# A change to a kernel

A Trainium2 kernel in raw Bass. Each change is traced through the code before it is run; then its result is given, and at the end why.

## The inputs

From the reference program:

~~~python
D_MODEL = 1024
BATCH = 1
SEQ = 1024
DEPTH = 1
D_FF = 2816
GLA_HEADS = 4
GLA_DK = D_MODEL // 2
GLA_DV = D_MODEL
GLA_HK = GLA_DK // GLA_HEADS
GLA_HV = GLA_DV // GLA_HEADS
GLA_GATE_RANK = 16
GLA_GATE_NORMALIZER = 16.0
GLA_CHUNK = 64
CONV_DIM = D_MODEL
CONV_WIDTH = 31
SPLIT_SIZES = (GLA_DK, GLA_DK, GLA_DV, GLA_GATE_RANK, GLA_DV, 2 * CONV_DIM, 2 * D_MODEL)
SPLIT_POINTS = tuple(int(s) for s in np.cumsum(SPLIT_SIZES)[:-1])
MIX_IN_WIDTH = int(sum(SPLIT_SIZES))
EPS = 1e-6
kernel_name = "hybrid_gla_conformer_conv_macaron"
_drawn_inputs = setup_inputs
def setup_inputs(seed: int = 0) -> dict:
    key = jax.random.key(seed)
    ks = jax.random.split(key, 24)
    f32 = jnp.float32
    L = DEPTH
    def nrm(k, shape, scale):
        return jax.random.normal(k, shape, f32) * scale
    def gain(k, shape):
        return 1.0 + 0.05 * jax.random.normal(k, shape, f32)
    return {
        "x": jax.random.normal(ks[0], (BATCH, SEQ, D_MODEL), f32),
        "ffn1_pre_g": gain(ks[1], (L, D_MODEL)),
        "ffn1_w_in": nrm(ks[2], (L, D_MODEL, 2 * D_FF), D_MODEL ** -0.5),
        "ffn1_w_out": nrm(ks[3], (L, D_FF, D_MODEL), D_FF ** -0.5),
        "ffn1_post_g": gain(ks[4], (L, D_MODEL)),
        "mix_pre_g": gain(ks[5], (L, D_MODEL)),
        "w_mix_in": nrm(ks[6], (L, D_MODEL, MIX_IN_WIDTH), D_MODEL ** -0.5),
        "gla_w_gate_up": nrm(ks[7], (L, GLA_GATE_RANK, GLA_DK), GLA_GATE_RANK ** -0.5),
        "gla_b_gate": nrm(ks[8], (L, GLA_DK), 0.1),
        "gla_norm_g": gain(ks[9], (L, GLA_HV)),
        "gla_w_proj": nrm(ks[10], (L, GLA_DV, D_MODEL), GLA_DV ** -0.5),
        "conv_dw_w": nrm(ks[11], (L, CONV_WIDTH, CONV_DIM), CONV_WIDTH ** -0.5),
        "conv_dw_b": nrm(ks[12], (L, CONV_DIM), 0.02),
        "conv_ln_g": gain(ks[13], (L, CONV_DIM)),
        "conv_ln_b": nrm(ks[14], (L, CONV_DIM), 0.02),
        "conv_w_proj": nrm(ks[15], (L, CONV_DIM, D_MODEL), CONV_DIM ** -0.5),
        "w_mix_out": nrm(ks[16], (L, D_MODEL, D_MODEL), D_MODEL ** -0.5),
        "mix_post_g": gain(ks[17], (L, D_MODEL)),
        "ffn2_pre_g": gain(ks[18], (L, D_MODEL)),
        "ffn2_w_in": nrm(ks[19], (L, D_MODEL, 2 * D_FF), D_MODEL ** -0.5),
        "ffn2_w_out": nrm(ks[20], (L, D_FF, D_MODEL), D_FF ** -0.5),
        "ffn2_post_g": gain(ks[21], (L, D_MODEL)),
    }
def setup_inputs(seed=0):
    import zlib
    import numpy as np
    out = dict(_drawn_inputs(seed))
    spreads = {}
    factors = {'conv_dw_b': 2.878, 'conv_ln_b': 5.617, 'ffn2_post_g': 3.473}
    for name, (base, spread) in spreads.items():
        noise = np.random.default_rng([zlib.crc32(name.encode()), seed]).standard_normal(out[name].shape)
        drawn = base * np.exp(spread * noise) if base else spread * noise
        out[name] = __import__('jax').numpy.asarray(drawn.astype(out[name].dtype))
    for name, factor in factors.items():
        out[name] = (out[name] * factor).astype(out[name].dtype)
    return out
~~~

## The kernel

This version passes the check below. Parts that the changes do not touch are left out, as marked.

~~~python
import concourse.bass as bass
from concourse import mybir
from contextlib import ExitStack
D, SEQ, DFF = 1024, 1024, 2816
HEADS, DK, DV, RANK = 4, 128, 256, 16
TAPS = 31
EPS = 1e-6
P = 128
KT = D // P
TT = SEQ // P
HALF = SEQ // 2
FB = DFF // P
C_Q, C_K, C_V = 0, HEADS * DK, 2 * HEADS * DK
C_LR = C_V + HEADS * DV
# ... lines 15 to 22 left out
S_GP = S_HEAD + 8 * HEADS
# ... lines 24 to 27 left out
U_GP = U_HEAD + 16 * HEADS
# ... lines 29 to 33 left out
G_LN = G_HEAD + 16 * HEADS
# ... lines 35 to 88 left out
def raw_landed(n, l):
    count = lambda x: 1 if OUT_RAW[out_step(x)[0]] is None else 2
# ... lines 91 to 97 left out
CPLACE = [0, 1, 2, 5, 6, 7, 3, 4]
# ... lines 99 to 116 left out
def build(nc, x, ffn1_w_in, ffn1_w_out, ffn1_post_g, w_mix_in, gla_w_gate_up, gla_w_proj, conv_w_proj,
# ... lines 118 to 136 left out
    c_d = scratch("c_d", (KT, P, SEQ))
    m_d = scratch("m_d", (KT, P, SEQ))
    f_d = scratch("f_d", (NM, P, 8, HALF))
    with ctx:
# ... lines 141 to 199 left out
        ub = at("ub", 176, [P, 2, SEQ + TAPS - 1])
        c_out = at("c_out", 184.25, [P, SEQ])
# ... lines 202 to 205 left out
        CB = at("CB", 144, [P, KT, SEQ])
# ... lines 207 to 214 left out
        cw = at("cw", 205.75, [P, 8 * TAPS])
# ... lines 216 to 222 left out
        PG = nc.alloc_psum_tensor("PG", [P, 2, 1024], F32)
        GL, CACC = PG[:, 0, :], PG[:, 1, :]
# ... lines 225 to 279 left out
        o_sq, o_rs, pool_mul, conv_step, conv_free, ot_stored = [sem(n) for n in (
            "o_sq", "o_rs", "pool_mul", "conv_step", "conv_free", "ot_stored")]
        gate_stored = [sem("gate_stored0"), sem("gate_stored1")]
        c_stored = [sem("c_stored0"), sem("c_stored1")]
        ot_full = [sem("ot_full0"), sem("ot_full1")]
        ot_lo, ct_lo, c_early, c_late, c_sum = [sem(n) for n in ("ot_lo", "ct_lo", "c_early", "c_late", "c_sum")]
        m_ready, centred, sq_ready, sq_sum, rs_ready, diag_ready, scaled, c_act, mm_t = [sem(n) for n in (
            "m_ready", "centred", "sq_ready", "sq_sum", "rs_ready", "diag_ready", "scaled", "c_act", "mm_t")]
        gt_full = [sem("gt_full0"), sem("gt_full1")]
# ... lines 289 to 294 left out
        def _(sp):
# ... lines 296 to 388 left out
            def step_load(n, l, ov):
# ... lines 390 to 398 left out
                sp.wait_ge(stored, 16 * (NM * n + m + 1) + (O_EXTRA if stored is o_stored else 0))
                sp.dma_start(f_raw[:, r, 0, :], f_d[m, :, form, :]).then_inc(f_full[r], 16)
                if OUT_RAW[name] is not None:
# ... lines 402 to 425 left out
            sp.dma_start(W0[:, 0, 0:4, :], w1v[:, 0:4, 0:P]).then_inc(w0_in, 16)
            load_xt(0, 0)
            load_xt(0, 1)
            sp.dma_start(W0[:, 0, 4:8, :], w1v[:, 4:8, 0:P]).then_inc(gate_full[0], 16)
            load_xt(0, 2)
            load_xt(0, 3)
            sp.dma_start(W0[:, 1, :, :], w1v[:, :, ds(DFF, P)]).then_inc(up_full[0], 16)
            load_xt(0, 4)
            sp.dma_start(ident[:, :], ident_c).then_inc(ident_in, 16)
            for part in range(len(XT_PARTS[1])):
                load_xt(1, part)
            gate_raw(1, w1v, 1)
            up_raw(1, w1v, 1)
            pair_raw(0, 2, 0, w1v)
            sp.dma_start(cw[:, :], taps_c).then_inc(taps_in, 16)
            sp.dma_start(masks[:, :, :], masks_c).then_inc(mask_in, 16)
            hidden_phase(0, w1v, o1v)
            out_phase(0, o1v, 0, ffn1_post_g, xv, x1_d, x_stored)
            def head(h, first):
                s = S_HEAD + 8 * h
                par = [(S_HEAD + j) % 2 for j in range(8)]
                if first:
                    two_blocks(s + J_QK, par[J_QK], wmv, C_Q + h * DK, wmv, C_K + h * DK)
                    sp.wait_ge(g_done, G_N1B + 4)
                else:
                    one_block(s + J_OG0, par[J_OG0], wmv, C_OG + h * DV)
                    one_block(s + J_OG1, par[J_OG1], wmv, C_OG + h * DV + P)
                    sp.wait_ge(g_done, G_HEAD + 16 * h - 15)
                for part in range(2):
                    sp.dma_start(wgu[part * RANK:(part + 1) * RANK, :], gla_w_gate_up[0, :, ds(h * DK, DK)])\
                        .then_inc(wgu_full, 16)
                if not first:
                    store_c(h - 1, 0)
                    two_blocks(s + J_QK, par[J_QK], wmv, C_Q + h * DK, wmv, C_K + h * DK)
                wide(s + J_V, par[J_V], wmv, C_V + h * DV)
                if not first:
                    for d in range(2):
                        store_ot(h - 1, d)
                two_blocks(s + J_CA, par[J_CA], wmv, C_UA + 2 * h * P, wmv, C_UB + 2 * h * P)
                two_blocks(s + J_CB, par[J_CB], wmv, C_UA + (2 * h + 1) * P, wmv, C_UB + (2 * h + 1) * P)
                if not first:
                    store_c(h - 1, 1)
                for a, j in ((0, J_G0), (1, J_G1)):
                    two_blocks(s + j, par[j], wmv, C_GA + (2 * h + a) * P, wmv, C_GB + (2 * h + a) * P)
            def store_ot(h, d):
                sp.wait_ge(g_free[d], G_HEAD // 2 + 8 * h + 8)
                sp.dma_start(ot_d[ds(2 * h + d, 1), :, :].rearrange("a p t -> p (a t)"), ot_out[:, :])\
                    .then_inc(ot_stored, 16)
            def store_c(h, a):
                sp.wait_ge(conv_free, 2 + 2 * h + a + 1)
                sp.dma_start(c_d[ds(2 * h + a, 1), :, :].rearrange("a p t -> p (a t)"), c_out[:, :])\
                    .then_inc(c_stored[a], 16)
            head(0, True)
            with sp.Fori(1, HEADS) as h:
                head(h, False)
            wide(S_GP, S_GP % 2, wgv, 0)
            wide(S_GP + 1, (S_GP + 1) % 2, wgv, 2 * P)
            sp.wait_ge(ot_stored, 32 * (HEADS - 1))
            sp.wait_ge(g_done, G_HEAD + 16 * (HEADS - 1) + H_DIAG + 1)
            store_c(HEADS - 1, 0)
            for half in range(2):
                for k in range(OT_EARLY):
                    sp.dma_start(OTF[half][k][:, :], ot_d[k, :, half * HALF:(half + 1) * HALF]).then_inc(ot_full[half], 16)
            sp.wait_ge(g_done, G_HEAD + 16 * (HEADS - 1) + H_O + 2)
            for a in range(2):
                sp.wait_ge(c_stored[a], 16 * (HEADS - 1))
# ... lines 492 to 501 stand in the diff
                sp.dma_start(gt[:, n % 2, :, :],
                             gate_d[which, f:f + 2, :, half * HALF:(half + 1) * HALF].rearrange("a p t -> p a t"))\
                    .then_inc(gt_full[n % 2], 16)
            for n in range(8):
                if 2 <= n < 4:
                    sp.wait_ge(m_ready, n - 1)
# ... lines 508 to 517 stand in the diff
            for i in range(4):
                for half in range(2):
                    n = 2 * i + half
                    if n < 2:
                        sp.wait_ge(m_stored[half], 64)
                    else:
                        sp.wait_ge(mm_t, n - 1)
                    gates(n, 1)
                    sp.dma_start(mt[:, half, :, :],
                                 m_d[2 * i:2 * i + 2, :, half * HALF:(half + 1) * HALF].rearrange("a p t -> p a t"))\
                        .then_inc(mt_full[half], 16)
                s = S_CP + i + 1
                if i == 0:
                    sp.wait_ge(sq_sum, KT - 1)
                    oraw(0)
                    oraw(1)
                elif i < 3:
                    wide(s, s % 2, wcv, (i + 1) * 2 * P)
            oraw(2)
            sp.wait_ge(mm_t, 7)
            residual(1, x1_d, 0)
            sp.wait_ge(mm_t, 8)
            oraw(3)
            post_gain(1, mix_post_g)
            oraw(4)
            residual(1, x1_d, 1)
            oraw(5)
            residual(1, x1_d, 2)
            oraw(6)
            pre_gain(ffn2_pre_g)
            oraw(7)
            gate_raw(0, w2v, 0)
            up_raw(0, w2v, 0)
            gate_raw(1, w2v, 1)
            up_raw(1, w2v, 1)
            for t in range(TT):
                store_x(1, x2_d, x_stored, t)
                if t + 3 < TT:
                    residual(1, x1_d, t + 3)
            hidden_phase(1, w2v, o2v)
            for t in range(TT):
                sp.wait_ge(x_stored[t], 32)
            out_phase(1, o2v, 2, ffn2_post_g, x2_d, outv, [out_stored] * TT)
            sp.wait_ge(out_stored, 16 * TT)
        @block.tensor
        def _(pe):
            def dense(dst, hi, lo, xh, xl, ks=range(KT), ready=None, halfway=None):
                for n, k in enumerate(ks):
                    if halfway and n == KT // 2:
                        halfway()
                    if ready and n in ready:
                        pe.wait_ge(*ready[n])
                    pe.matmul(dst, hi(k), xh(k), start=(n == 0), stop=False)
                    pe.matmul(dst, hi(k), xl(k), start=False, stop=False)
                    last = pe.matmul(dst, lo(k), xh(k), start=False, stop=(n == KT - 1))
                return last
            def unit(u, p, s, par, half, nblk, ready=None, ks=range(KT), halfway=None):
                pe.wait_ge(w_lo, s + 1)
                if not (isinstance(u, int) and u == 0):
                    pe.wait_ge(unit_free[p], u)
                tok = slice(half * HALF, (half + 1) * HALF)
                for b in range(nblk):
                    col = slice(b * P, (b + 1) * P)
                    last = dense(PU[:, p, b, :], lambda k: w_h[:, par, k, col], lambda k: w_l[:, par, k, col],
                                 lambda k: XH[:, k, tok], lambda k: XL[:, k, tok], ks, None if b else ready, halfway and halfway[b])
                last.then_inc(unit_done, 1)
# ... lines 584 to 657 left out
            def product(n, name, j, par, slot=None, fills=None):
# ... lines 659 to 676 left out
                for k in range(4):
                    if fills is not None:
# ... lines 679 to 722 left out
            def raw_block(up, half, bank, spread=None):
                dst = BANK[bank][0]
                for k in range(KT):
                    if spread is not None and k == (6 if spread else 4):
# ... lines 727 to 808 left out
            def out_phase(n):
                def block(dst, s, t, first, final):
                    tok = slice(t * P, (t + 1) * P)
                    pe.matmul(dst, f_h[s][:, 0, tok], f_h[s][:, 1, :], start=first, stop=False)
# ... lines 813 to 852 left out
            def head(h, first):
# ... lines 854 to 910 left out
                if first:
# ... lines 912 to 947 left out
                diagonal()
                hu(J_G0, 0)
                states(0)
                hu(J_G0, 1)
                states(1)
                hu(J_G1, 0)
                outputs(0)
                hu(J_G1, 1)
                outputs(1)
            def out_transposes(h, d):
                n = H_OT + d - 1
                g_wait(n % 2, G_HEAD // 2 + 8 * h + n // 2 + 1)
                for c in range(TT):
                    last = pe.transpose(GL[:, c * P:(c + 1) * P], ON[:, c, d * P:(d + 1) * P], ident[:, :])
                last.then_inc(g_done, 1)
            head(0, True)
            with pe.Fori(1, HEADS) as h:
                head(h, False)
            def gp(e, half, halfway=None):
                unit(U_GP // 2 + e, half, S_GP + e, (S_GP + e) % 2, half, 2, None, GP_KS, halfway)
            def gp_part(half, b, ks, order=None):
                tok = slice(half * HALF, (half + 1) * HALF)
                col = slice(b * P, (b + 1) * P)
                par = S_GP % 2
                for n, k in enumerate(ks):
                    if order is not None:
                        pe.wait_ge(ot_lo, order + n + 1)
                    dst = PU[:, half, b, :]
                    pe.matmul(dst, w_h[:, par, k, col], XH[:, k, tok], start=(k == 0), stop=False)
                    pe.matmul(dst, w_h[:, par, k, col], XL[:, k, tok], start=False, stop=False)
                    last = pe.matmul(dst, w_l[:, par, k, col], XH[:, k, tok], start=False, stop=(k == KT - 1))
                return last
            early = range(OT_EARLY)
            pe.wait_ge(w_lo, S_GP + 1)
            pe.wait_ge(unit_free[0], U_GP // 2)
            gp_part(0, 0, early, 0)
            gp_part(0, 1, early)
            pe.wait_ge(unit_free[1], U_GP // 2)
            gp_part(1, 0, early, OT_EARLY)
            out_transposes(HEADS - 1, 0)
            gp_part(1, 1, early)
            out_transposes(HEADS - 1, 1)
            for n, k in enumerate(range(OT_EARLY, KT)):
                for half in range(2):
                    gp_part(half, 0, (k,), 2 * OT_EARLY + 2 * n + half)
                    last = gp_part(half, 1, (k,))
                    if k == KT - 1:
                        last.then_inc(unit_done, 1)
            def mean():
                pe.wait_ge(c_sum, KT - 1)
                for half in range(2):
                    g_wait(half, G_LN // 2)
                    pe.matmul(PG[:, half, 0:512], ones_m[:, :], vr[:, half, :], start=True, stop=True).then_inc(g_done, 1)
            def variance():
                pe.wait_ge(sq_sum, KT - 1)
                g_wait(0, G_LN // 2 + 1)
                for c in range(TT):
                    last = pe.matmul(PG[:, 0, c:c + 1], vr[:, c // 4, (c % 4) * P:(c % 4 + 1) * P], ones_m[:, 0:1],
                                     start=True, stop=True)
                last.then_inc(g_done, 1)
            def rows():
                pe.wait_ge(diag_ready, 1)
                g_wait(1, G_LN // 2 + 1)
                for half in range(2):
                    last = pe.matmul(PG[:, 1, half * 512:(half + 1) * 512], ones_m[:, :], vr[:, half, :],
# ... lines 1013 to 1020 stand in the diff
            gp(3, 1)
            for i in range(4):
                for half in range(2):
                    ready = {n: (ct_lo, 8 * half + n + 1) for n in range(KT)} if i == 0 else None
                    unit(U_CP // 2 + i, half, S_CP + i, (S_CP + i) % 2, half, 2, ready, CT_KS)
            mix_out()
            hidden_phase(1)
            out_phase(1)
        @block.scalar
        def _(act):
            A = act.activation
            def hi(par, full, used, nblk=2):
                act.wait_ge(raw_full[par], full)
                if used is not None:
                    act.wait_ge(unit_done, used)
                A(w_h[:, par, :, 0:nblk * P], w_raw[:, par, :, 0:nblk * P], ACT.Copy).then_inc(w_hi, 1)
            def full(s, turns):
                return 32 * (s // 2 + 1) + 32 * turns
            def ohi(n):
                k = OUT_KS[n]
                act.wait_ge(o_full[n % 2], 16 * (n // 2 + 1))
                if k == 0:
                    act.wait_ge(w_lo, S_CP + 3)
                elif k == 5:
                    act.wait_ge(w_lo, S_CP + 4)
                elif k == 6:
                    act.wait_ge(mm_t, 8)
                elif k == 7:
                    act.wait_ge(h_lo, 8)
                else:
                    act.wait_ge(unit_done, U_END)
                A(o_h[k][:, :], o_raw[:, n % 2, :], ACT.Copy).then_inc(o_hi, 1)
            def facc(t):
                return FACC[:, t * D:(t + 1) * D]
            squares = [0, 0, 0]
            def square(t, kind, junk):
                for n, done in zip(squares, (sq1, sq2, sq_half)):
                    if n:
                        act.wait_ge(done, n)
                squares[kind] += 1
                A(junk, facc(t).rearrange("p (a n) -> p a n", a=2), ACT.Square, accum_out=st[:, 12 * kind + t % 4:12 * kind + t % 4 + 1])\
                    .then_inc((sq1, sq2)[kind], 1)
            def half_square(t, c, q, kind, col):
                for n, done in zip(squares, (sq1, sq2, sq_half)):
                    if n:
                        act.wait_ge(done, n)
                squares[kind] += 1
                f = t * D + c * HALF
                A(junk[q][:, 0, :], FACC[:, f:f + HALF], ACT.Square, scale=1.0 / 16, accum_out=st[:, col:col + 1])\
                    .then_inc((sq1, sq2, sq_half)[kind], 1)
            def square_early(n, q, t):
                act.wait_ge(o_drained, N_DRAIN * n + DRAINED["P3"] + t - 3)
                half_square(t, 1, q, 2, 24 + t % 4)
            def square1(t, q, *ready):
                act.wait_ge(*ready)
                if t >= 4:
                    act.wait_ge(rs1, 8 * q + t - 3)
                square(t, 0, junk[q])
            def square2(t, p0, buf):
                act.wait_ge(x_new, p0 - 8 + t + 1)
                if t >= 4:
                    act.wait_ge(rs2, p0 - 8 + t - 3)
                square(t, 1, buf)
            def scale(t, p0):
                act.wait_ge(x_stored[t], 2 * p0)
# ... lines 1086 to 1098 left out
            def form(n, name, j, par, slot=None, freed=None):
# ... lines 1100 to 1107 left out
                if freed is not None:
                    act.wait_ge(p_done, freed)
                A(ws[:, SLOTS.index(slot or name), 0, :, :], form_source(name, par), ACT.Copy).then_inc(form_hi, 1)
            def front_forms(n, first, last):
                for name, j, slot, freed in FRONT_W[first:last]:
# ... lines 1113 to 1316 left out
            def head(h, first, final):
                u0 = U_HEAD + 16 * h
                g0 = G_HEAD + 16 * h
                def ahead(j, nblk=2):
                    s = S_HEAD + j + 1
                    used = u0 + 2 * j
                    if first and j == J_OG1:
# ... lines 1324 to 1333 left out
                def exps(first, last):
                    for m in range(first, last):
                        act.wait_ge(d_ready, 8 * h + m + 1)
                        A(R[:, m % 3, :], R[:, m % 3, :], ACT.Exp, scale=1.0 / 16).then_inc(e_ready, 1)
                if first:
# ... lines 1339 to 1369 left out
                if not first:
# ... lines 1371 to 1427 left out
            with act.Fori(1, HEADS - 1) as h:
                head(h, False, False)
            head(HEADS - 1, False, True)
# ... lines 1431 to 1446 left out
            for half in range(2):
                act.wait_ge(unit_done, U_GP + half + 1)
                act.wait_ge(gate_stored[half], 32 * HEADS)
# ... lines 1450 to 1455 left out
            for k in range(KT):
# ... lines 1457 to 1461 left out
                if k == 0:
                    A(vr[:, :, :].rearrange("p a n -> p (a n)"), CB[:, CPLACE[0], :], ACT.Square).then_inc(sq_ready, 1)
# ... lines 1464 to 1466 left out
                A(sq[:, k % 2, :], CB[:, CPLACE[k], :], ACT.Square).then_inc(sq_ready, 1)
# ... lines 1468 to 1470 left out
            for k in range(KT):
# ... lines 1472 to 1475 left out
                c = CB[:, CPLACE[k], :]
                A(c, c, ACT.Silu, scale=cols[:, V_LG + k:V_LG + k + 1],
                  bias=cols[:, V_LB + k:V_LB + k + 1]).then_inc(c_act, 1)
            for half in range(2):
                act.wait_ge(unit_done, U_CP - 1 + half)
                for k in CT_KS:
                    act.wait_ge(c_act, k + 1)
                    A(XH[:, k, half * HALF:(half + 1) * HALF], CB[:, CPLACE[k], half * HALF:(half + 1) * HALF],
# ... lines 1484 to 1516 left out
        def _(dve):
            TT_, STT, TS = dve.tensor_tensor, dve.scalar_tensor_tensor, dve.tensor_scalar
            posts = [0]
            def post(t, q):
# ... lines 1521 to 1526 left out
                if t in POOL_TILES:
                    dve.wait_ge(pre_mul, multiplied(q, t))
                    STT(f, f, r, res, ALU.mult, ALU.add).then_inc(x_new, 1)
# ... lines 1530 to 1534 left out
                TT_(f, f, res, ALU.add).then_inc(x_new, 1)
# ... lines 1536 to 1544 left out
            def post_halves(t, q):
# ... lines 1546 to 1550 left out
                STT(f, f, st[:, 4 + t % 4:5 + t % 4], res, ALU.mult, ALU.add).then_inc(x_new, 1)
# ... lines 1552 to 1591 left out
            def sums(n, j, par, pairs):
# ... lines 1593 to 1601 left out
                TT_(s1, a21, a22, ALU.add).then_inc(form_sum, 1)
# ... lines 1603 to 1609 left out
            def take(n, j, par, name):
# ... lines 1611 to 1623 left out
                TT_(dst[:, par, :], BANK[PRODUCTS[product][2]][par], buf[:, par, :], ALU.add).then_inc(taken, 1)
# ... lines 1625 to 1644 left out
            def hidden_pair(n, j, par, last=False, first=0):
                for name in TAKES[first:5]:
# ... lines 1647 to 1656 left out
            def hidden_sums(n, m, e, parts=range(4), o=None):
# ... lines 1658 to 1660 left out
                if 0 in parts:
# ... lines 1662 to 1664 left out
                    TT_(s_buf[:, 0, :], e0, o0, ALU.add).then_inc(s_part, 1)
# ... lines 1666 to 1730 left out
            def drain(n, name, t):
# ... lines 1732 to 1738 left out
                elif name == "P6":
                    dve.wait_ge(o_drained, base + t + 1)
                    op = TT_(c21, bank, c11, ALU.add)
                elif name == "P5":
                    dve.wait_ge(o_drained, base + DRAINED["P6"] + t + 1)
                    op = TT_(c12, bank, c21, ALU.add)
                elif name == "P7":
                    dve.wait_ge(o_drained, base + DRAINED["P5"] + t + 1)
                    TT_(c22, bank, c12, ALU.add).then_inc(o_drained, 1)
                    op = TT_(c21, bank, c21, ALU.add)
                elif name == "P4":
                    dve.wait_ge(o_drained, base + DRAINED["P7"] + 2 * t + 2)
                    op = TT_(c21, bank, c21, ALU.add)
                elif name == "P3":
                    op = TT_(c12, bank, c12, ALU.add)
                else:
                    op = TT_(c11, bank, c11, ALU.add)
# ... lines 1756 to 1786 left out
            def xsq_add(half, k):
# ... lines 1788 to 1790 left out
                first = sq_x[:, (KT * half) % 4, :] if k == 1 else s_x[:, half, :]
                TT_(s_x[:, half, :], first, sq_x[:, (KT * half + k) % 4, :], ALU.add).then_inc(xsq_sum, 1)
            def x_eps_add(half):
                dve.wait_ge(x_var, half + 1)
                TS(st[:, 8 * half:8 * half + 4], BANK["YW"[half]][1][:, 0:4], EPS, None, ALU.add).then_inc(x_eps, 1)
# ... lines 1796 to 1873 left out
                g_scale(1)
                raw_hidden(0)
                xt_norm("B12")
                xt_norm("B22")
                xt_rest("B12")
                xt_rest("B22")
                raw_hidden(1)
                xt_sum("T1")
                xt_sum("T2")
                xt_sum("T3")
                pair_hidden(0)
                xt_rest("T2")
                dve.wait_ge(form_lo, forms_done(0, 2, "S1"))
                form_rest("A11")
                xt_rest("T1")
                pair_hidden(1)
                form_rest("A12")
                xt_rest("T3")
                form_rest("S3")
                dve.wait_ge(x_lo, fills_of(0, "T1") + 4)
                take(0, 2, 0, "U2")
                xt_sum("T4")
                dve.wait_ge(x_lo, fills_of(0, "T3") + 4)
                hidden_sums(0, 0, (E[:, 0, :], E[:, 1, :]), range(4), (sb1[:, 1, :], u3[:, 1, :]))
                take(0, 2, 0, "U4")
                form_rest("S4")
                take(0, 2, 0, "C11")
                xt_rest("T4")
                form_rest("A22")
                dve.wait_ge(o_stored, 32)
                dve.wait_ge(e_stored, 16)
                sums(0, 3, 1, 1)
                hidden_pair(0, 2, 0, False, 3)
                sums(0, 4, 0, 2)
                hidden_pair(0, 3, 1)
                hidden_sums(0, 1, (hid[:, 0, 0, :], hid[:, 0, 1, :]))
            def front_rest(n):
                for t in range(4):
                    t1_sum(n, t)
                sums(n, 1, 1, 0)
                x_rest(n, "B12")
                x_rest(n, "B22")
                whole_hidden(n, 0)
                take(n, 1, 1, "C11")
                for t in range(4):
                    t2_sum(n, t)
                x_rest(n, "T1")
                whole_hidden(n, 1)
                x_rest(n, "T2")
                x_rest(n, "T3")
            hidden_phase(0)
            out_phase(0, 0)
            def n1_fill(half, fps):
                fill(lambda p, b: PG[:, p, b * 512:(b + 1) * 512], g_free, V_MIX, half, 0, fps)
            n1_fill(0, (0, 1))
            drain(0, "P2", 0), gain_half(4, 0, 0)
            drain(0, "P2", 1), post_halves(4, 0), gain_half(5, 0, 0)
            n1_fill(0, (2, 3))
            drain(0, "P2", 2), post_halves(5, 0), gain_half(6, 0, 0)
            drain(0, "P2", 3), post_halves(6, 0), gain_half(7, 0, 0), post_halves(7, 0)
            dve.wait_ge(const_set, 3)
            dve.wait_ge(taps_in, 16)
            dve.wait_ge(mask_in, 16)
            dve.memset(A_sb[:, :, :], 0.0).then_inc(gla_zero, 1)
            for a in range(2):
                dve.memset(ub[:, a, 0:TAPS - 1], 0.0).then_inc(conv_free, 1)
# ... lines 1940 to 1946 stand in the diff
                    for half in range(2):
                        n = 2 * w + half
                        tok = slice(half * HALF, (half + 1) * HALF)
                        src = ub[:, a, half * HALF + w:half * HALF + w + HALF]
                        if w == 0:
                            dve.wait_ge(pool_mul, 8 * h + 6 + 2 * a)
                            op = TS(CACC[:, tok], src, tap, cols[:, ds(V_CB + a + 2 * h, 1)], ALU.mult, ALU.add)
                        else:
# ... lines 1955 to 1961 stand in the diff
                dve.wait_ge(g_done, G_HEAD + 16 * h + H_OT + d + 1)
                dve.wait_ge(pool_mul, 8 * h + 4)
                if d and dst is ot_out:
                    dve.wait_ge(ot_stored, 32 * h + 16)
                STT(dst[:, :] if dst is ot_out else dst[:, d, :], GL, cols[:, V_GN + d:V_GN + d + 1], og[:, d, :],
                    ALU.mult, ALU.mult).then_inc(g_free[d], 1)
            def head(h, first):
                g0 = G_HEAD + 16 * h
                gf = G_HEAD // 2 + 8 * h
                un = U_HEAD // 2 + 8 * h
                def minus(m):
                    r = R[:, m % 3, :]
                    if m == 0:
                        TT_(r.rearrange("p (c n) -> p c n", n=P), bc[:, :, P - 1:P].to_broadcast([P, TT, P]), bc,
                            ALU.subtract).then_inc(d_ready, 1)
                        return
                    n = 1 << (m - 1)
                    bv = b_sb[:, :].rearrange("p (c s n) -> p c s n", s=2, n=n)
                    rv = r.rearrange("p (c s n) -> p c s n", s=2, n=n)
                    mid = bv[:, :, 0, n - 1:n].to_broadcast([P, SEQ // (2 * n), n])
                    TT_(rv[:, :, 1, :], bv[:, :, 1, :], mid, ALU.subtract)
                    TT_(rv[:, :, 0, :], mid, bv[:, :, 0, :], ALU.subtract).then_inc(d_ready, 1)
                def times(m):
                    dve.wait_ge(e_ready, 8 * h + m + 1)
                    r = R[:, m % 3, :]
                    if m == 0:
                        TT_(r, r, k_sb[:, :], ALU.mult).then_inc(t_ready, 1)
                        return
                    n = 1 << (m - 1)
                    rv, qv, kv = [y.rearrange("p (c s n) -> p c s n", s=2, n=n) for y in (r, q_sb[:, :], k_sb[:, :])]
                    TT_(rv[:, :, 1, :], rv[:, :, 1, :], qv[:, :, 1, :], ALU.mult)
                    TT_(rv[:, :, 0, :], rv[:, :, 0, :], kv[:, :, 0, :], ALU.mult).then_inc(t_ready, 1)
                def select(lv):
                    dve.wait_ge(gla_zero, 2)
                    if lv:
                        dve.wait_ge(g_free[(H_LV + lv - 1) % 2], gf + (H_LV + lv - 1) // 2 + 1)
                    dve.wait_ge(g_done, g0 + H_LV + lv + 1)
                    dve.nop(nofuse=True)
                    if lv == 7:
                        dve.copy_predicated(A_sb[:, :, :], masks[:, lv:lv + 1, :].to_broadcast([P, TT, P]),
                                            GL.rearrange("p (c n) -> p c n", n=P)).then_inc(g_free[H_DIAG % 2], 1)
                        return
                    n = 1 << lv
                    right = "p c (s a n) -> p c s a n"
                    dve.copy_predicated(
                        A_sb[:, :, :].rearrange(right, a=2, n=n)[:, :, :, 1, :],
                        masks[:, lv:lv + 1, :].rearrange(right, a=2, n=n)[:, :, :, 1, :].to_broadcast([P, TT, P // (2 * n), n]),
                        GL[:, lv % 2 * 512:lv % 2 * 512 + 512].rearrange("p (c s n) -> p c s n", c=TT, n=n))\
                        .then_inc(g_free[(H_LV + lv) % 2], 1)
                if not first:
                    taps(h - 1, 1, 20, 26)
                    out_gate(h - 1, 0, ot_out)
                    taps(h - 1, 1, 26, 29)
                    out_gate(h - 1, 1, ot_out)
                    taps(h - 1, 1, 29, TAPS)
                dve.wait_ge(g_done, g0 + H_LG + 1)
                dve.wait_ge(lg_act, 4 * h + 2)
                TS(R[:, 1, :], GL, cols[:, ds(V_BG + h, 1)], 0.0, ALU.add, ALU.min).then_inc(g_free[0], 1)
                dve.wait_ge(g_free[0], gf + 1)
                dve.wait_ge(lg_act, 4 * h + 4)
                TT_(R[:, 1, :], R[:, 1, :], R[:, 0, :], ALU.subtract).then_inc(la_done, 1)
                dve.wait_ge(la_done, h + 1)
                for c in range(TT):
                    tok = slice(c * P, (c + 1) * P)
                    last = dve.tensor_tensor_scan(b_sb[:, tok], one_c[:, 0:1].to_broadcast([P, P]), R[:, 1, tok], 0.0,
                                                  ALU.mult, ALU.add)
                last.then_inc(b_done, 1)
                dve.wait_ge(b_done, h + 1)
                for m in range(3):
                    minus(m)
                for half in range(2):
                    dve.wait_ge(unit_free[half], un + J_QK + 1)
                for m in range(3):
                    times(m)
                dve.wait_ge(qb_exp, h + 1)
                TT_(qb[:, :], qb[:, :], q_sb[:, :], ALU.mult).then_inc(qb_ready, 1)
                dve.wait_ge(g_done, g0 + H_KT + 1)
                minus(3)
                times(3)
                select(0)
                minus(4)
                select(1)
                minus(5)
                times(4)
                times(5)
                select(2)
                minus(6)
                select(3)
                minus(7)
                times(6)
                times(7)
                select(4)
                select(5)
                taps(h, 0, 0, 8)
                select(6)
                taps(h, 0, 8, 18)
                select(7)
                taps(h, 0, 18, 26)
                def chain(first, last):
                    n = first - first // 4
                    for c in range(first, last):
                        if c in (0, 4):
                            dve.wait_ge(g_done, g0 + H_ST + c // 4 + 1)
                        if c == 4:
                            dve.wait_ge(g_free[0], gf + 6)
                        elif c:
                            dve.wait_ge(state_step, 5 * h + n)
                        op = STT(S_sb[:, c + 1, :], S_sb[:, c, :], el[:, c:c + 1], GL[:, (c % 4) * DV:(c % 4 + 1) * DV],
                                 ALU.mult, ALU.add)
                        if c in (3, 6):
                            op.then_inc(g_free[c // 4], 1)
                        else:
                            op.then_inc(state_step, 1)
                            n += 1
                dve.wait_ge(el_ready, h + 1)
                if not first:
                    dve.wait_ge(ot_stored, 32 * h)
                chain(0, 4)
                taps(h, 0, 26, TAPS)
                chain(4, 7)
                taps(h, 1, 0, 20)
            head(0, True)
            with dve.Fori(1, HEADS) as h:
# ... lines 2085 to 2091 stand in the diff
                    m = mt[:, half, :, :]
                    dve.wait_ge(unit_free[half], U_GP // 2 + 1)
                    TT_(m, m, gt[:, half, :, :], ALU.mult).then_inc(m_ready, 1)
                    return
                dve.wait_ge(unit_done, U_GP + 2 * e + half + 1)
                TT_(gt[:, half, :, :], PU[:, half, :, :], gt[:, half, :, :], ALU.mult).then_inc(unit_free[half], 1)
# ... lines 2098 to 2109 stand in the diff
                dve.wait_ge(sq_ready, k + 1)
                if k > 1:
                    dve.wait_ge(sq_sum, k - 1)
                TT_(vrf, vrf, sq[:, k % 2, :], ALU.add).then_inc(sq_sum, 1)
            dve.wait_ge(g_done, G_LN + 2)
            for k in range(KT):
                if k < KT - 1:
                    v = c_tile(k).rearrange("p (a n) -> p a n", a=2)
                    TT_(v, v, PG[:, :, 0:512], ALU.subtract).then_inc(centred, 1)
                else:
                    for half in range(2):
                        v = CB[:, CPLACE[k], half * HALF:(half + 1) * HALF]
                        TT_(v, v, PG[:, half, 0:512], ALU.subtract).then_inc(g_free[half], 1)
                if k >= 2:
                    square_sum(k - 1)
                if k == 5:
                    gated(2, 0)
            square_sum(KT - 1)
            dve.wait_ge(g_done, G_LN + 3)
            TS(st[:, 0:TT], PG[:, 0, 0:TT], EPS, None, ALU.add).then_inc(g_free[0], 1)
            gated(2, 1)
            dve.wait_ge(rs_ready, 1)
            for c in range(TT):
                last = TS(vr[:, c // 4, (c % 4) * P:(c % 4 + 1) * P], ident[:, :], st[:, 8 + c:9 + c], float(D),
                          ALU.mult, ALU.mult)
            last.then_inc(diag_ready, 1)
            dve.wait_ge(g_done, G_LN + 4)
            for k in range(KT):
                TT_(c_tile(k), c_tile(k), PG[:, 1, :], ALU.mult).then_inc(scaled if k < KT - 1 else g_free[1], 1)
            gated(3, 0)
            for half in range(2):
                for n, k in enumerate(CT_KS):
                    tok = slice(half * HALF, (half + 1) * HALF)
                    dve.wait_ge(xt_hi, 32 + 8 * half + n + 1)
                    TT_(XL[:, k, tok], CB[:, CPLACE[k], tok], XH[:, k, tok], ALU.subtract).then_inc(ct_lo, 1)
                if half == 0:
                    gated(3, 1)
            for i in range(4):
                for half in range(2):
                    n = 2 * i + half
                    dve.wait_ge(unit_done, U_CP + n + 1)
                    dve.wait_ge(gt_full[half], 64 + 16 * (i + 1))
                    TT_(gt[:, half, :, :], PU[:, half, :, :], gt[:, half, :, :], ALU.mult).then_inc(unit_free[half], 1)
                    dve.wait_ge(unit_free[half], U_CP // 2 + i + 1)
                    dve.wait_ge(mt_full[half], 16 * (i + 1))
                    TT_(hf[:, :, :], gt[:, half, :, :], mt[:, half, :, :], ALU.add).then_inc(mm_t, 1)
                    dve.wait_ge(h_hi, n + 1)
                    k = slice(2 * i, 2 * i + 2)
                    TT_(HW[half][:, k, 1, :], hf[:, :, :], HW[half][:, k, 0, :], ALU.subtract).then_inc(h_lo, 1)
            for t in range(4):
                mix_drain(0, t)
            post(0, 1), post(1, 1), pre(0), post(2, 1), pre(1), post(3, 1), pre(2), pre(3)
            mix_drain(1, 0), post(4, 1)
            mix_drain(1, 1), pre(4), post(5, 1)
            mix_drain(1, 2), pre(5), post(6, 1)
            mix_drain(1, 3)
            x_rest(1, "B11")
            pre(6)
            x_rest(1, "B21")
            post(7, 1)
            pre(7)
            front_rest(1)
            hidden_phase(1)
            out_phase(1, 2)
            drain(1, "P2", 0), gain_half(4, 2, 0)
            for t in range(1, 4):
# ... lines 2176 to 2178 left out
        def _(pool):
# ... lines 2180 to 2188 left out
            def front_forms(n, first, last):
                for name, j, slot, freed in FRONT_W[first:last]:
# ... lines 2191 to 2212 left out
            def form_sums(j, par):
# ... lines 2214 to 2218 left out
                PT(s1, a21, a22, ALU.add).then_inc(form_sum, 1)
# ... lines 2220 to 2249 left out
            def rstd(src, dst, n, scale, pows, done, eps=EPS):
                pool.nop(nofuse=True)
                PS(src, src, scale, eps, ALU.mult, ALU.add).then_inc(pow_in, 1)
# ... lines 2253 to 2271 left out
            def rs_early(t, q):
                j = 24 + t % 4
                pool.wait_ge(sq_half, 4 * (q // 2) + t - 3)
                PS(st[:, j:j + 1], st[:, j:j + 1], 1.0, 4.0 * EPS, ALU.mult, ALU.add).then_inc(half_eps, 1)
            def rs_late(t, q, pows):
# ... lines 2277 to 2281 left out
                PT(st[:, j:j + 1], st[:, j:j + 1], st[:, 24 + j:25 + j], ALU.add).then_inc(pow_in, 1)
                pool.wait_ge(pow_in, pows)
                PT(st[:, 4 + j:5 + j], st[:, j:j + 1], half_c[:, 0:1], ALU.pow).then_inc(rs1, 1)
            def staggered(q0, p0, ts, pows):
                for t in (*ts, None):
                    if t is not None:
                        pows += 1
                        rs(1, t, q0, pows)
                    if t is None or t > ts[0]:
                        pows += 1
                        rs(2, ts[-1] if t is None else t - 1, p0, pows)
# ... lines 2293 to 2318 left out
            def head(h, first, final):
# ... lines 2320 to 2327 left out
                if first:
# ... lines 2329 to 2343 left out
                for a, j in ((0, J_CA), (1, J_CB)):
                    pool.wait_ge(conv_free, 2 * h + a + 1)
                    for half in range(2):
                        pool.wait_ge(unit_free[half], un + j + 1)
                        PT(ub[:, a, TAPS - 1 + half * HALF:TAPS - 1 + (half + 1) * HALF], tmp[:, half, 0, :],
# ... lines 2349 to 2359 left out
            def early_lo(half):
                tok = slice(half * HALF, (half + 1) * HALF)
                for k in range(OT_EARLY):
                    pool.wait_ge(xt_hi, 16 + OT_EARLY * half + k + 1)
                    PT(XL[:, k, tok], OTF[half][k][:, :], XH[:, k, tok], ALU.subtract).then_inc(ot_lo, 1)
            head(0, True, False)
            with pool.Fori(1, HEADS - 1) as h:
                head(h, False, False)
            head(HEADS - 1, False, True)
            lo(S_GP + 1, (S_GP + 1) % 2)
            for n, k in enumerate(range(OT_EARLY, KT)):
                for half in range(2):
                    tok = slice(half * HALF, (half + 1) * HALF)
                    pool.wait_ge(xt_hi, 16 + 2 * OT_EARLY + 2 * n + half + 1)
                    PT(XL[:, k, tok], og[:, k % 2, tok], XH[:, k, tok], ALU.subtract).then_inc(ot_lo, 1)
            vrf = vr[:, :, :].rearrange("p a n -> p (a n)")
            pool.wait_ge(c_early, 16 * (KT - 2))
            for k in range(1, KT - 2):
                if k > 1:
                    pool.wait_ge(c_sum, k - 1)
                PT(vrf, CB[:, CPLACE[0], :] if k == 1 else vrf, CB[:, CPLACE[k], :], ALU.add).then_inc(c_sum, 1)
# ... lines 2381 to 2407 left out
def kernel(**inputs):
# ... lines 2409 to 2420 left out
    taps = np.asarray(inputs["conv_dw_w"])[0].reshape(TAPS * KT, P).T
    arrays["c_taps"] = np.ascontiguousarray(taps)
# ... lines 2423 to 2429 left out
~~~

## The check

Each version is built for the chip and then run in the instruction-level simulator with its race detector on. The run must end, and the outputs must be finite and agree with the reference within bounds. A version can fail by a data race, a semaphore race, a deadlock, NaN or inf, wrong values, a read of memory that it has not written, or a refusal by the build. The simulator fills memory that was never written with NaN and refuses most reads of bytes that still belong to an earlier tile.

## Change 1, to the kernel above

~~~diff
--- before.py
+++ after.py
@@ -492,10 +492,12 @@
             for k in range(KT - 2):
                 sp.dma_start(CB[:, CPLACE[k], :], c_d[k, :, :]).then_inc(c_early, 16)
             wide(S_GP + 2, S_GP % 2, wgv, 4 * P)
-            store_c(HEADS - 1, 1)
+            sp.wait_ge(c_stored[0], 16 * HEADS)
+            sp.wait_ge(ot_lo, 2 * KT)
+            sp.dma_start(CB[:, CPLACE[KT - 2], :], c_d[KT - 2, :, :]).then_inc(c_late, 16)
             wide(S_GP + 3, (S_GP + 1) % 2, wgv, 6 * P)
+            sp.wait_ge(conv_free, 2 + 2 * HEADS)
             for a in range(2):
-                sp.wait_ge(c_stored[a], 16 * HEADS)
                 sp.wait_ge(gate_stored[a], 32 * HEADS)
             def gates(n, which):
                 f, half = n // 2 * 2, n % 2
@@ -508,10 +510,6 @@
                 elif n >= 4:
                     sp.wait_ge(m_stored[n % 2], 16 * (n // 2))
                 gates(n, 0)
-                if n == 1:
-                    sp.wait_ge(ot_lo, 2 * KT)
-                    for k in (KT - 2, KT - 1):
-                        sp.dma_start(CB[:, CPLACE[k], :], c_d[k, :, :]).then_inc(c_late, 16)
                 if n == 3:
                     wide(S_CP, S_CP % 2, wcv, 0)
             wide(S_CP + 1, (S_CP + 1) % 2, wcv, 2 * P)
@@ -1013,8 +1011,7 @@
                                      start=True, stop=True)
                 last.then_inc(g_done, 1)
             gp(1, 0)
-            gp(1, 1)
-            mean()
+            gp(1, 1, (None, mean))
             gp(2, 0)
             gp(2, 1)
             gp(3, 0, (variance, rows))
@@ -1940,7 +1937,7 @@
             n1_fill(1, range(4))
             dve.memset(S_sb[:, 0, :], 0.0).then_inc(gla_zero, 1)
             bc = b_sb[:, :].rearrange("p (c n) -> p c n", n=P)
-            def taps(h, a, first, last):
+            def taps(h, a, first, last, result=c_out):
                 per = 2 * TAPS - 1
                 for w in range(first, last):
                     tap = cw[:, ds(8 * w + a + 2 * h, 1)]
@@ -1955,7 +1952,9 @@
                             dve.wait_ge(conv_step, per * (2 * h + a) + n - 1)
                             if w == TAPS - 1:
                                 dve.wait_ge(c_stored[1 - a], 16 * (h + a))
-                            dst = c_out[:, tok] if w == TAPS - 1 else CACC[:, tok]
+                                if result is not c_out:
+                                    dve.wait_ge(ot_lo, 2 * KT)
+                            dst = result[:, tok] if w == TAPS - 1 else CACC[:, tok]
                             op = STT(dst, src, tap, CACC[:, tok], ALU.mult, ALU.add)
                         op.then_inc(conv_step if n < per else conv_free, 1)
             def out_gate(h, d, dst):
@@ -2085,7 +2084,7 @@
                 head(h, False)
             for d in range(2):
                 out_gate(HEADS - 1, d, og)
-            taps(HEADS - 1, 1, 20, TAPS)
+            taps(HEADS - 1, 1, 20, TAPS, CB[:, CPLACE[KT - 1], :])
             def gated(e, half):
                 dve.wait_ge(gt_full[half], 16 * (e + 1))
                 if e == 0:
@@ -2098,12 +2097,14 @@
             vrf = vr[:, :, :].rearrange("p a n -> p (a n)")
             def c_tile(k):
                 return CB[:, CPLACE[k], :]
+            dve.wait_ge(c_late, 16)
+            dve.wait_ge(c_sum, KT - 3)
+            TT_(vrf, vrf, c_tile(KT - 2), ALU.add).then_inc(c_sum, 1)
+            dve.wait_ge(conv_free, 2 + 2 * HEADS)
+            dve.wait_ge(c_sum, KT - 2)
+            TT_(vrf, vrf, c_tile(KT - 1), ALU.add).then_inc(c_sum, 1)
             gated(0, 0)
             gated(0, 1)
-            for k in (KT - 2, KT - 1):
-                dve.wait_ge(c_late, 32)
-                dve.wait_ge(c_sum, k - 1)
-                TT_(vrf, vrf, c_tile(k), ALU.add).then_inc(c_sum, 1)
             gated(1, 0)
             gated(1, 1)
             def square_sum(k):
~~~

### Trace

1. The hunks, in order.
   - SP, after `wide(S_GP + 2, ...)`: `store_c(HEADS - 1, 1)` goes. SP now waits `c_stored[0]` 64 and `ot_lo` 16, loads conv tile 6 into CB (`c_late` +16), issues `wide(S_GP + 3)`, then waits `conv_free` 10. The waits for `c_stored[a]` 64 go.
   - SP, `n == 1`: the two late loads go.
   - PE: `mean()` moves inside `gp(1, 1)` through `halfway`.
   - DVE `taps`: new `result` operand, plus an `ot_lo` wait on the last tap.
   - DVE: the last `taps` call targets `CB[:, CPLACE[KT - 1], :]`.
   - DVE: the two `c_sum` adds move ahead of `gated(0, *)`, with new waits.

2. Places. `CPLACE = [0, 1, 2, 5, 6, 7, 3, 4]`, so tile 6 is slot 3 and tile 7 is slot 4. CB starts at 144 KiB with 4 KiB per slot, so slot 3 is 156–160, slot 4 is 160–164, and CB ends at 176. `ub` starts at 176 and holds 2·1054·4 = 8432 bytes; `c_out` is at 184.25. The tap source therefore does not overlap the new destination.

3. Who held slots 3 and 4 before? The old code loaded them only after `ot_lo` 16, while the other six slots load earlier. The buffer whose last reader increments `ot_lo` is `og`: `PT(XL[:, k, tok], og[:, k % 2, tok], ...).then_inc(ot_lo, 1)`. The Pool increments number 2·OT_EARLY + 2·(8 − OT_EARLY) = 16, so 16 is the total. Each late subtraction first waits on `xt_hi`, so the conversion filling XH has finished too. The new tap write is preceded by `dve.wait_ge(ot_lo, 2 * KT)`, and the tile 6 load by the same wait on SP. Could the removed `gate_stored` wait have guarded these slots too? A gate staging buffer would be live while `og` is live, so it cannot share `og`'s bytes. The declaration of `og` is left out.

4. Tap trips for h = 3, a = 1: `per` = 61, w from 20 to 30, n from 40 to 61. For w = 20 and 29, `dst` is CACC. At w = 30, n = 60 and 61 wait `c_stored[1 - a]`, that is `c_stored[0]`, for 16·(3+1) = 64. Four `store_c(h, 0)` give 64, the last waiting `conv_free` 9, which taps(3, 0) supplies. n = 60 increments `conv_step` and n = 61 increments `conv_free`, making 2 + 8 = 10. Both halves of tile 7 are written before any reader: DVE's add waits `conv_free` 10, and the Trainium skill states that the VectorE queue is strict FIFO and that a semaphore makes the same-engine read safe.

5. Does the DRAM copy of tile 7 have another reader? The printed loads of `c_d` are k = 0..5 and k = 6. The k = 0..5 loads follow `c_stored[a]` 48: tiles 0, 2, 4 on one and 1, 3, 5 on the other. `c_stored[1]` now ends at 48, and no printed wait asks it for 64 any more; in the loop DVE asks at most 16·2 of it, at a = 0, h = 2, and 48 at h = 3. That wait is met by `store_c(2, 1)`.

6. Is the `c_stored[0]` wait of 64 unambiguous? Store (3, 0) is issued only after `conv_free` 9, and taps(2, 1) had to see 48 already, so one store is in flight. `c_late` carries one DMA and DVE waits for its full 16.

7. Can the earlier `ot_lo` wait on SP deadlock, since `wide(S_GP + 3)` now follows it? Step S_GP+3 shares its parity with S_GP+1, whose weights gp(1) reads. ACT cannot overwrite that half of `w_h` until gp(1) is done, and gp(1) follows gp(0), which itself needs `ot_lo` 16. So no producer of `ot_lo` can need the S_GP+3 weights. The OTF loads and `wide(S_GP + 2)` precede the wait.

8. Can DVE's `ot_lo` wait deadlock? Its inputs are both `out_gate(HEADS - 1, d, og)`, which precede the taps on DVE, ACT's conversions, Pool's subtractions and PE's transposes. PE's early `gp_part` calls wait only on `w_lo`, early `ot_lo` counts and `unit_free`. Pool starts its convolution sum only after its last `ot_lo`. ACT's lines 1431–1446 are left out; nothing printed there waits on the taps.

9. `c_sum`. Pool runs k = 1..5, giving 5. DVE waits `c_late` 16 and `c_sum` 5 (KT − 3), adds tile 6 to reach 6, waits `conv_free` 10 and `c_sum` 6, and adds tile 7 to reach 7. PE's `mean` waits KT − 1 = 7. The counts agree, and the order of addition is as before, so values are unchanged. All operands are fp32 in SBUF across 128 partitions.

10. `mean` inside gp(1, 1). `halfway and halfway[b]` gives None for b = 0 and `mean` for b = 1; `dense` calls it at n = 4. The interruption writes PG while the open group accumulates in `PU[:, 1, 1, :]`. The Trainium skill says `first_mm` clears only the bank holding its output, so the open group survives. PG[:, 1] is CACC: its last reader is n = 61 of the taps, and `c_sum` 7 comes from DVE after `conv_free` 10. GL is covered by `c_sum` 7 too: both `out_gate` calls precede those adds on DVE. `vr` is finished at 7.

11. Cycle test for that hook: gp(1, 1) now needs DVE's two adds. Those need SP's tile load, Pool's sum and the taps, none of which needs gp(1). gp(1, *) needs `unit_free` at U_GP//2 + 1, and `gated(0, *)` waits for that same count before its multiply, which has no `unit_free` increment, so ACT supplies it. `gated(1, 1)` waits for gp(1, 1), and sits after the adds on DVE. `g_done` G_LN + 2 is awaited afterwards. The chain is acyclic.

12. SP's gate loads. Formerly both `c_stored` at 64 preceded `gates(0, 0)`. If `gt` covers `ub` or `c_out`, what protects them now? `conv_free` 10 ends all tap reads of `ub` and `cw`. `c_stored[0]` 64 ends the last DMA read of `c_out`, and `c_stored[1]` 48 the one before. The last tap no longer writes `c_out`. The `gate_stored` waits remain. At n = 2 SP waits `m_ready` 1 from `gated(0, 0)`, which of SP's loads needs only ones already issued. That closes too.

13. Weighing. Every count met the available increments and no cycle appeared. The riskiest new access is DVE writing slot 4 over `og`; it is closed by `dve.wait_ge(ot_lo, 2 * KT)`. The residue is the unseen ACT lines and the exact place of `og`. The forecast is that the version passes.

Verdict before the run: it passes the check (chance of passing: 88 in 100).

### Result

The version passed the check.

## Why change 1 passed

A near version failed with a data race:

~~~text
RaceCondition: Single-core race (core 0)
WRITE(gt_164) without proper synchronization with prior op READ(ub_144) which is DVE instruction #1289, but this WRITE is only synchronized with DVE instructions through #1287. The current op is SDMA packets on HWDGE queue of SP (qSPDynamicHW) engines 0,1,2,3,4,5,6,7,8,9,10,11,12,13,14,15 (#367 on engine 0).
[cut]
~~~

From that version to this one:

~~~diff
--- before.py
+++ after.py
@@ -497,4 +497,5 @@
             sp.dma_start(CB[:, CPLACE[KT - 2], :], c_d[KT - 2, :, :]).then_inc(c_late, 16)
             wide(S_GP + 3, (S_GP + 1) % 2, wgv, 6 * P)
+            sp.wait_ge(conv_free, 2 + 2 * HEADS)
             for a in range(2):
                 sp.wait_ge(gate_stored[a], 32 * HEADS)
~~~

The easiest place to break it was `store_c(HEADS - 1, 1)`. Besides storing tile 7, it made SP wait for `conv_free` 2 + 2·3 + 1 + 1 = 10, the end of the last tap set, and a later wait asked `c_stored[1]` for 64. The change removes both. In their place stands `sp.wait_ge(conv_free, 2 + 2 * HEADS)`, again 10, before the `gt` loads of `gates`.

The near version lacks only that line. Its message names a WRITE of `gt` by a DMA on SP's queue against a READ of `ub` by DVE instruction #1289, ordered only through #1287. In the printed code the readers of `ub` are the taps, through `src`, so #1289 is likely a tap of the last call; the message does not say which. SP's remaining waits do not cover it: `c_stored[0]` 64 needs only `conv_free` 9, and `ot_lo` 16 follows from `out_gate`, which precedes those taps.

The other new accesses are ordered as well. The last tap's write into CB slot 4 follows `dve.wait_ge(ot_lo, 2 * KT)`, and the `c_sum` counts 5, 6, 7 meet their waits. The rule, from the message and the code: a DMA that reuses bytes which another engine reads must be issued behind a barrier, or behind a wait for a count that cannot come before their last reader is complete.

The trace in hindsight. Step 12 decided it: "`conv_free` 10 ends all tap reads of `ub`" is the line whose absence fails in the near version. Its conditional "If `gt` covers `ub`" is settled by that message.

Step 5 words one aside wrongly: "in the loop DVE asks at most 16·2 of it". `dve.Fori(1, HEADS)` runs to h = 3, so the 48 that the same sentence gives for h = 3 is asked inside the loop, by `taps(h, 0, ...)`; three stores supply it, so its conclusion stands.

Step 3 speaks of "the removed `gate_stored` wait", which is false: the diff keeps that wait, as step 12 says, and only the tile 6 load now precedes it on SP. Step 3 also rested on the left-out placement of `og` and guessed at the gate staging buffer; steps 8 and 11 rested on left-out ACT lines. The passing run settles these for the simulator only. Step 13 named the write into slot 4 as riskiest, while the near version's fault was the one closed in step 12.

To carry over. When a change drops a store because its data now stays on chip, list what the store's waits also ordered: here the end of the tap reads of `ub`, before a later DMA writes `gt` over those bytes.
